# A change to a kernel

A Trainium2 kernel in raw Bass. Each change is traced through the code before it is run; then its result is given, and at the end why.

## The inputs

From the reference program:

~~~python
D_MODEL = 1024
BATCH = 1
SEQ = 512
DEPTH = 1
CHUNK = 64
Q_BLOCK = 128
N_MEM = 256
MIX_WIDTH = D_MODEL
FOX_WIDTH = MIX_WIDTH // 2
HGRN_WIDTH = MIX_WIDTH - FOX_WIDTH
FOX_HEAD_DIM = 64
FOX_HEADS = FOX_WIDTH // FOX_HEAD_DIM
HGRN_KEY_DIM = 128
HGRN_HEADS = HGRN_WIDTH // HGRN_KEY_DIM
HGRN_VAL_DIM = HGRN_WIDTH // HGRN_HEADS
X_HEADS = 4
X_HEAD_DIM = D_MODEL // X_HEADS
D_FF = 4 * D_MODEL
EPS = 1e-6
SPLITS = (FOX_WIDTH, FOX_WIDTH, FOX_WIDTH, FOX_HEADS, HGRN_WIDTH, HGRN_WIDTH, HGRN_WIDTH, HGRN_WIDTH)
IN_COLS = sum(SPLITS)
CONV_CH = D_MODEL
CONV_K = 31
D_INNER = 2 * D_MODEL
HEAD_DIM = 64
N_HEADS = D_INNER // HEAD_DIM
N_GROUPS = 8
HEADS_PER_GROUP = N_HEADS // N_GROUPS
D_STATE = 128
SSM_CONV_K = 4
XBC_CH = D_INNER + 2 * N_GROUPS * D_STATE
FFN_HIDDEN = ((8 * D_MODEL // 3 + 255) // 256) * 256
RMS_EPS = 1e-6
LN_EPS = 1e-5
OFF_Z = 2 * CONV_CH
OFF_XBC = OFF_Z + D_INNER
OFF_DT = OFF_XBC + XBC_CH
OFF_GATE = OFF_DT + N_HEADS
def setup_inputs(seed=0):
    out = dict(first_inputs(seed))
    for name, value in second_inputs(seed + 1).items():
        if name != "x":
            out[name + "_2"] = value
    return out
def setup_inputs(seed=0):
    import zlib
    import numpy as np
    out = dict(_drawn_inputs(seed))
    spreads = {}
    factors = {'hgrn_lb_logits': 7.492,
     'hgrn_norm_g': 4.696,
     'norm_x_g': 8.0,
     'norm_mem_g': 8.0,
     'gate_b_2': 8.0,
     'glu_b_2': 5.726,
     'conv_dw_b_2': 3.191,
     'conv_ln_b_2': 6.3,
     'conv_pw_b_2': 3.911,
     'ssm_conv_b_2': 2.914,
     'norm_ff_g': 8.0}
    for name, (base, spread) in spreads.items():
        noise = np.random.default_rng([zlib.crc32(name.encode()), seed]).standard_normal(out[name].shape)
        drawn = base * np.exp(spread * noise) if base else spread * noise
        out[name] = jnp.asarray(drawn.astype(out[name].dtype))
    for name, factor in factors.items():
        out[name] = (out[name] * factor).astype(out[name].dtype)
    return out
~~~

## The kernel

This version passes the check below. Parts that the changes do not touch are left out, as marked.

~~~python
from contextlib import ExitStack
import concourse.bass as bass
from concourse import mybir
import numpy as np
P = 128
S = 512
D = 1024
KT = D // P
TT = S // P
NMEM = 256
MT = NMEM // P
EPS = 1e-6
# ... lines 13 to 17 left out
FD = 64
# ... lines 19 to 21 left out
CONV_K = 31
SK = 4
GROUPS = 8
HPG = 4
NSH = GROUPS * HPG
FF2 = 2816
# ... lines 28 to 34 stand in the diff
I32 = mybir.dt.int32
ALU = mybir.AluOpType
ACT = mybir.ActivationFunctionType
AX_X = mybir.AxisListType.X
def stream():
    at, out = {}, []
    def add(name, items):
        at[name] = len(out)
# ... lines 43 to 55 left out
                 [("w1", KT * c + t) for t in range(KT)] + [("w2", t, c) for t in range(KT)]])
    add("dt", [("dt", 0)])
    add("glu", [x for t in range(KT) for x in (("val", t), ("glu", t))])
# ... lines 59 to 65 stand in the diff
    add("gconv", [("gconv", t) for t in range(KT)])
    add("pw", [("pw", t) for t in range(KT)])
    add("w_out2", [("w_out2", t) for t in range(KT)])
    f = 0
    for c, n in enumerate(CHUNK2):
        add(f"gu{c}", [x for t in range(n) for x in (("gate", f + t), ("up", f + t))])
# ... lines 72 to 76 left out
AT, STREAM = stream()
# ... lines 78 to 111 left out
ARENA = 15366
# ... lines 113 to 116 left out
def block_kernel(nc, xT, memT, weights, weights6, vectors, consts, scratch, spill, outT):
    with ExitStack() as ctx:
# ... lines 119 to 121 left out
        def sem(name):
            if name not in sems:
                sems[name] = ctx.enter_context(nc.semaphore(name))
            return sems[name]
# ... lines 126 to 137 left out
        std = sb("std", [P, S])
        sq = sb("sq", [P, 2, S])
        xt = sb("xt", [P, 2, S])
        small = sb("small", [P, 256])
        arena = sb("arena", [P, ARENA])
# ... lines 143 to 145 left out
        def carve(base, at, *shape):
            n = int(np.prod(shape))
            a = base[:, at[0]:at[0] + n]
            at[0] += n
            assert at[0] <= (ARENA if base is arena else 2 * KT * S), at[0]
            if len(shape) == 2:
                return a.rearrange("p (a b) -> p a b", a=shape[0])
            if len(shape) == 3:
                return a.rearrange("p (a b c) -> p a b c", a=shape[0], b=shape[1])
            return a
        bank = [ctx.enter_context(nc.psum_tensor(f"bank{s}", [P, S], F32)) for s in range(4)]
        work = [ctx.enter_context(nc.psum_tensor(f"work{s}", [P, S], F32)) for s in range(4)]
        def V(name, t=0, n=1):
            return vec[:, VOFF[name] + t:VOFF[name] + t + n]
        def C(name, t=0):
            return cst[:, COFF[name] + t * P:COFF[name] + (t + 1) * P]
        ones, ident, tri = C("ones"), C("ident"), C("tri")
# ... lines 163 to 169 left out
        at = [0]
# ... lines 171 to 176 left out
        at = [0]
# ... lines 178 to 180 left out
        at = [r1]
        fPT = carve(arena, at, 2, S)
        at = [r1 + HG * S]
        memk, memv = carve(arena, at, KT * NMEM), carve(arena, at, MT, D)
        at = [r4]
        fS = carve(arena, at, 4, S)
        at = [r1 + 2 * S]
        nfb = carve(arena, at, 2, S)
        at = [0]
        xqf, xP = carve(arena, at, KT * S), carve(arena, at, 4, NMEM)
        at = [r1]
        xPT = carve(arena, at, 2, MT, S)
        at = [0]
        VW = S + CONV_K - 1
        vpad = carve(arena, at, KT, VW)
        r5 = at[0]
        rawp = carve(arena, at, 2, S + SK - 1)
        xf = carve(arena, at, 4, S)
        xdt, xde, btok = carve(arena, at, TT, 2 * P), carve(arena, at, 3, 2 * P), carve(arena, at, 3, P)
        zs2 = carve(arena, at, 2, 2, S)
        cbm, Ab, Mm = carve(arena, at, S), carve(arena, at, 2, S), carve(arena, at, 2, S)
        Ss, acs = carve(arena, at, 3, P), carve(arena, at, S)
        staged = reset
        lev = cst[:, COFF["lev"]:COFF["lev"] + 2 * S]
# ... lines 205 to 211 stand in the diff
        def cv(t):
            return vpad[:, t, 0:S]
# ... lines 214 to 220 stand in the diff
        bank_free = [sem(f"bank_free{s}") for s in range(4)]
        wk_done = [sem(f"wk_done{s}") for s in range(4)]
        wk_free = [sem(f"wk_free{s}") for s in range(4)]
        x_ready, h_upd, sq_done, ssum_rdy = sem("x_ready"), sem("h_upd"), sem("sq_done"), sem("ssum_rdy")
# ... lines 225 to 237 left out
        uses, used = {}, [0] * 4
        def wait_full(eng, key):
            b, n = uses[key]
            eng.wait_ge(wk_done[b], n + 1)
            return work[b]
        def free(ins, key):
            ins.then_inc(wk_free[uses[key][0]], 1)
        def wait_read(eng, key):
            b, n = uses[key]
            eng.wait_ge(wk_free[b], n + 1)
        block = ctx.enter_context(nc.Block())
        @block.tensor
        def _(pe):
            mm, turn = nc.tensor.matmul, nc.tensor.transpose
            def strip(j, X, kts=range(KT), xn=None, i=None, per=4, w=S):
# ... lines 253 to 256 left out
                for n, k in enumerate(kts):
                    if xn is not None:
                        pe.wait_ge(x_ready, val(xn[n] + 1, i, KT))
# ... lines 260 to 262 left out
                    last = mm(bank[s][:, 0:w], lo, tile(X[0], k, w), start=False, stop=(n == len(kts) - 1))
                last.then_inc(strip_done, 1)
            def tiles_from(name, n=KT):
                return [XN[name] + k for k in range(n)]
            def work_bank(key, b):
                uses[key] = (b, used[b])
                if used[b]:
                    pe.wait_ge(wk_free[b], used[b])
                used[b] += 1
                return work[b]
            def norm(k, b=3):
                w = work_bank(("norm", k), b)
                pe.wait_ge(ssum_rdy, k + 1)
                mm(w[:, :], ones, ssum[:, :], start=True, stop=True).then_inc(wk_done[b], 1)
            def turn_tile(key, b, src, n=TT):
                w = work_bank(key, b)
                for c in range(n):
                    last = turn(w[:, c * P:(c + 1) * P], src[:, c * P:(c + 1) * P], ident)
                last.then_inc(wk_done[b], 1)
# ... lines 282 to 298 left out
            for t in range(HG):
                for l in range(LEVELS):
# ... lines 301 to 312 left out
                    for c in range(TT):
                        last = mm(w[:, c * P:(c + 1) * P], a[:, c * P:(c + 1) * P], b[:, c * P:(c + 1) * P],
                                  start=True, stop=True)
                    last.then_inc(wk_done[l % 2], 1)
# ... lines 317 to 321 left out
                for c in range(3):
                    last = mm(w[:, c * P:(c + 1) * P], hkt[:, c, :], hgi[:, c, t * P:(t + 1) * P],
                              start=True, stop=True)
                last.then_inc(wk_done[3], 1)
# ... lines 326 to 328 left out
                for c in range(TT):
                    last = mm(w[:, c * P:(c + 1) * P], hgi[:, c, t * P:(t + 1) * P], hattn[:, c * P:(c + 1) * P],
                              start=True, stop=(c == 0))
                    if c:
                        last = mm(w[:, c * P:(c + 1) * P], hS[:, c - 1, :], hZ[:, 2, c * P:(c + 1) * P],
                                  start=False, stop=True)
                last.then_inc(wk_done[2], 1)
                w = work_bank(("hn", t), 3)
                wait_read(pe, ("ho", t))
                mm(w[:, :], ones, sq[:, t % 2, :], start=True, stop=True).then_inc(wk_done[3], 1)
            def nf(hd):
# ... lines 340 to 342 left out
                mm(w[:, :], ident[0:FH, hd:hd + 1].broadcast_to([FH, P]), fneg[0:FH, :], start=True,
                   stop=True).then_inc(wk_done[2], 1)
            def fox_scores(u):
                hd, i = u // TT, u % TT
# ... lines 347 to 350 left out
                mm(w[:, i * P:(i + 1) * P], ident_bf[:, :], neg_bf[:, :], start=False, stop=True)\
                    .then_inc(wk_done[u % 2], 1)
            def fox_out(u):
                hd, i = u // TT, u % TT
# ... lines 355 to 358 left out
                for c in range(i + 1):
                    last = mm(work[3][po:po + FD, i * P:(i + 1) * P], fv[:, c, hd * FD:(hd + 1) * FD],
                              fPT[:, u % 2, c * P:(c + 1) * P], start=(c == 0), stop=(c == i))
                if u % 8 == 7:
                    last.then_inc(wk_done[3], 1)
# ... lines 364 to 395 left out
            def x_scores(u):
# ... lines 397 to 400 left out
                for c in range(2):
                    k = 2 * a + c
                    last = mm(w[:, 0:NMEM], xqf[:, k * S + i * P:k * S + (i + 1) * P],
                              memk[:, k * NMEM:(k + 1) * NMEM], start=(c == 0), stop=(c == 1))
                last.then_inc(wk_done[u % 2], 1)
            def x_out(k):
# ... lines 407 to 409 left out
                for c in range(MT):
                    last = mm(w[:, :], memv[:, c, k * P:(k + 1) * P], xPT[:, a % 2, c, :],
                              start=(c == 0), stop=(c == MT - 1))
                last.then_inc(wk_done[3], 1)
# ... lines 414 to 445 left out
            w = work_bank("dacs", 2)
            pe.wait_ge(sem("s_acs"), 1)
            for c in range(TT):
                turn(w[:, c * NSH:(c + 1) * NSH], xt[0:NSH, 1, c * P:(c + 1) * P], ident[0:NSH, 0:NSH])
# ... lines 450 to 455 stand in the diff
                    pe.wait_ge(sem("g_xf"), 4 * g + q + 1)
                    turn_tile(("x", g, q), q, x[q])
                pe.wait_ge(sem("g_xf"), 4 * g + 4)
                turn_tile(("b", g), 2, x[2], 3)
                w = work_bank(("cb", g), 3)
                for c in range(TT):
# ... lines 462 to 518 stand in the diff
                    norm(NORM["conv"])
                if n == 5:
# ... lines 521 to 528 left out
            for c, nt in enumerate(CHUNK2):
                if c == 0:
                    for n in range(2 * nt):
                        strip(AT["gu0"] + n, XA, xn=tiles_from("ffn") if n == 0 else None)
# ... lines 533 to 542 left out
        def _(sp):
# ... lines 544 to 565 left out
        def _(pool):
            def low(j):
# ... lines 568 to 616 stand in the diff
                pool.drain().then_inc(h_upd, 1)
            lows(AT["gu0"] + 4, NS)
        @block.scalar
        def _(act):
            act_ = nc.scalar.activation
            def high(j, i=None, per=4):
                act.wait_ge(raw_ready[j % 2], val(16 * (j // 2 + 1), i, 8 * per))
                act_(wh[j % 4][:, :], raw[j % 2][:, :], ACT.Copy)
                act_(wl[j % 4][:, :], raw[j % 2][:, :], ACT.Copy, scale=-1.0).then_inc(w_neg, 1)
            def step(j, i=None, per=4, last=False):
                if j + 4 < NS and not last:
                    act.wait_ge(strip_done, val(j + 1, i, per))
                    high(j + 4, i, per)
            def square(src, t, k, w=S):
                act.wait_ge(h_upd, k + 1)
                act_(sq[:, t % 2, 0:w], src, ACT.Square).then_inc(sq_done, 1)
            def high_tile(src, g, t, k, w=S):
                act.wait_ge(h_upd, k + 1)
                act_(tile(XA[0], t, w), src, ACT.Identity, scale=g).then_inc(hi_done, 1)
                act_(sq[:, t % 2, 0:w], src, ACT.Square).then_inc(sq_done, 1)
# ... lines 637 to 639 left out
            def eps_ap(e):
                return cst[:, COFF["eps"] + (0 if e == EPS else 1):COFF["eps"] + (0 if e == EPS else 1) + 1]
# ... lines 642 to 650 left out
            act_(neg_bf[:, :], C("neg"), ACT.Copy).then_inc(const_rdy, 1)
            root(NORM["in"])
            act.wait_ge(sem("lb_sub"), 1)
            act_(s_tmp[:, 4:12], s_tmp[:, 4:12], ACT.Exp).then_inc(sem("lb_exp"), 1)
# ... lines 655 to 657 left out
            for n in range(3 * HG):
                step(AT["hgrn"] + n)
                t = n % 4
                if n < 4:
                    act.wait_ge(sem("hg_raw"), n + 1)
                    act_(tile(hb, t), tile(hkk, t), ACT.Sigmoid)
                    act_(tile(hkk, t), tile(hkk, t), ACT.Sigmoid, scale=-1.0).then_inc(sem("hg_sig"), 1)
# ... lines 665 to 682 left out
            def level_exps(t, l):
# ... lines 684 to 687 left out
                act_(e[:, :, half:], e[:, :, half:], ACT.Exp).then_inc(sem("h_e"), 1)
            for t in range(HG):
                if t == 0:
                    level_exps(t, 1)
                for l in range(1, LEVELS):
# ... lines 693 to 702 left out
                    if t == 2 and l == 5:
                        act.wait_ge(sem("f_abs"), 1)
                        act_(xt[0:FH, 0, :], xt[0:FH, 0, :], ACT.Exp, scale=-1.0).then_inc(sem("f_exp"), 1)
# ... lines 706 to 709 left out
                act_(hE[:, 0, :], hE[:, 0, :], ACT.Exp).then_inc(sem("h_eb"), 1)
                act.wait_ge(sem("h_z"), 7 * t + LEVELS - 1)
                act_(hE[:, 1, :], tile(hb, t), ACT.Exp).then_inc(sem("h_eb"), 1)
# ... lines 713 to 725 left out
            def nf(hd):
                ps = wait_full(act, ("nf", hd))
# ... lines 728 to 789 left out
            for t in range(KT):
                act.wait_ge(sem("pre_x"), t + 1)
                act_(tile(XA[0], t), xt[:, t % 2, :], ACT.Copy).then_inc(hi_done, 1)
            step(AT["dt"])
            act.wait_ge(sem("s_abs"), 1)
            act_(xt[0:NSH, 0, :], xt[0:NSH, 0, :], ACT.Exp, scale=-1.0)
            act_(s_nea[0:NSH, :], V("a_log")[0:NSH, :], ACT.Exp).then_inc(sem("s_exp"), 1)
            act.wait_ge(sem("s_one"), 1)
            act_(xt[0:NSH, 1, :], xt[0:NSH, 1, :], ACT.Ln).then_inc(sem("s_exp"), 1)
            act.wait_ge(sem("s_acs"), 1)
            act.dma_start(scratch, acs[0:NSH, :]).then_inc(sem("acs_out"), 16)
            for n in range(2 * KT):
                j, t = AT["glu"] + n, n // 2
                step(j)
                if n % 2:
                    if t > 1:
                        act.wait_ge(sem("glu_v"), t - 1)
                    act.wait_ge(strip_done, j + 1)
# ... lines 808 to 817 stand in the diff
                ins.then_inc(bank_free[j % 4], 1)
            def group_in(g, k):
                j = AT["ssd", g, k]
# ... lines 821 to 823 left out
                if k < 4:
# ... lines 825 to 828 left out
                    leave(act_(r[:, SK - 1:], ps[:, :], ACT.Copy), j)
                    act.drain()
                    ct = [2 * g, 2 * g + 1, 16 + g, 24 + g][k]
                    act_(x, r[:, 0:S], ACT.Identity, bias=V("sc_b", ct), scale=V("sc_w", ct * SK))
                    act.drain().then_inc(sem("g_tap"), 1)
                else:
                    if g >= 2:
                        act.wait_ge(x_ready, x_of_group(g - 2) + 2)
                    leave(act_(zs2[:, g % 2, k - 4, :], ps[:, :], ACT.Silu), j)
                    act.drain().then_inc(sem("g_z"), 1)
                if 1 <= k <= 4:
                    act.wait_ge(sem("g_raw"), 4 * g + k)
                    if g >= 2:
                        act.wait_ge(sem("g_y"), 2 * g - 2)
                    act_(xfs[g % 2][k - 1], xt[:, (k - 1) % 2, :], ACT.Silu).then_inc(sem("g_xf"), 1)
# ... lines 844 to 859 stand in the diff
                if q:
# ... lines 861 to 867 stand in the diff
                act.wait_ge(strip_done, j + 1)
                if after:
                    act.wait_ge(*after)
                leave(act_(gates[t], bank[j % 4][:, :], ACT.Sigmoid, bias=V("gate_b", col + t)), j)
            act.wait_ge(sem("acs_out"), 16)
# ... lines 873 to 883 stand in the diff
                            if t:
                                act.wait_ge(sem("out0"), 16 * t)
                            leave(act_(staged, bank[j % 4][:, :], ACT.Copy), j)
                            act.drain().then_inc(sem("staged"), 1)
# ... lines 888 to 904 stand in the diff
                        y_square(g, 0)
                    elif k == 5 and g + 1 < GROUPS:
                        spread(2 * g + 2)
            y_square(GROUPS - 1, 1)
            act.wait_ge(sem("out0"), 16 * KT)
            act.dma_start(acc.rearrange("p (a b) -> p a b", a=KT), spill).then_inc(sem("acc_in"), 16)
            gate("gssm", KT, 6)
            group_root(GROUPS - 1)
            gate("gssm", KT, 7)
# ... lines 914 to 931 left out
            for t in range(KT):
                gate("gconv", 0, t, (sem("acc_g"), KT))
            act.drain().then_inc(sem("gates_s"), 1)
            for t in range(KT):
                step(AT["pw"] + t)
                act.wait_ge(sem("mixed"), t + 1)
                act_(tile(XA[0], t), tile(acc, t), ACT.Copy).then_inc(hi_done, 1)
            for n in range(KT):
# ... lines 940 to 942 left out
                if n == 0:
                    act.wait_ge(x_ready, XN["mix"] + KT)
# ... lines 945 to 953 left out
            for c, nt in enumerate(CHUNK2):
                turns = nt // 2
                with act.Fori(0, turns) as i:
                    for u in range(4):
                        step(AT[f"gu{c}"] + u, i)
                        if u % 2 == 0:
                            act.wait_ge(sem("ff_g"), i * 2 + (k + u // 2 + 1))
                            act_(sq[:, u // 2, :], xt[:, u // 2, :], ACT.Sigmoid).then_inc(sem("ff_s"), 1)
# ... lines 962 to 968 left out
        def _(dve):
            TTop, STT, TS = nc.vector.tensor_tensor, nc.vector.scalar_tensor_tensor, nc.vector.tensor_scalar
# ... lines 971 to 974 left out
            def leave(ins, j):
                ins.then_inc(bank_free[j % 4], 1)
            def split(src, X, k, w=S):
                copy(tile(X[0], k, w), src)
                dve.drain()
                TTop(tile(X[1], k, w), src, tile(X[0], k, w).bitcast(F32), ALU.subtract).then_inc(x_ready, 1)
# ... lines 981 to 987 left out
            def low_tile(src, g, t, name, w=S):
                dve.wait_ge(hi_done, HI[name] + t + 1)
                STT(tile(XA[1], t, w), src, g, tile(XA[0], t, w).bitcast(F32), ALU.mult, ALU.subtract)\
                    .then_inc(x_ready, 1)
# ... lines 992 to 1021 left out
            for n in range(3 * HG):
# ... lines 1023 to 1025 left out
                if 10 <= n <= 11:
                    dve.wait_ge(wk_done[t % 2], uses[("gi", t - 2)][1] + 1)
# ... lines 1028 to 1176 left out
            def fox_logits(u):
                hd, n = u // TT, (u % TT + 1) * P
                if u % TT == 0:
                    wait_read(dve, ("nf", hd))
                ps = wait_full(dve, ("fs", u))
                if u >= 4:
                    dve.wait_ge(wk_done[2], uses[("ft", u - 4)][1] + 1)
# ... lines 1184 to 1187 left out
            def mem_in_strip(n):
# ... lines 1189 to 1192 left out
                else:
                    t = n - KT
                    if t >= 2:
                        dve.wait_ge(wk_done[2], uses[("mv", t - 2)][1] + 1)
# ... lines 1197 to 1204 left out
            def split_work(key, k):
# ... lines 1206 to 1209 left out
                dve.drain().then_inc(x_ready, 1)
# ... lines 1211 to 1244 left out
            for u in range(XH * TT):
# ... lines 1246 to 1249 left out
                if u + 2 < XH * TT:
                    if u > 1:
                        dve.wait_ge(wk_done[2], uses[("xt", u - 2)][1] + 1)
# ... lines 1253 to 1294 left out
            def pre_low(t):
                dve.wait_ge(hi_done, HI["pre"] + t + 1)
                TTop(tile(XA[1], t), xt[:, t % 2, :], tile(XA[0], t).bitcast(F32), ALU.subtract).then_inc(x_ready, 1)
# ... lines 1298 to 1306 left out
            leave(TS(acs[0:NSH, :], ps[0:NSH, :], V("dt_b")[0:NSH, :], None, ALU.add), AT["dt"])
            dve.drain()
            STT(xt[0:NSH, 0, :], acs[0:NSH, :], -1.0, acs[0:NSH, :], ALU.mult, ALU.max)
            dve.drain().then_inc(sem("s_abs"), 1)
            one_plus(NSH, sem("s_exp"), sem("s_one"))
            log_one_plus(NSH, sem("s_exp"))
            STT(xt[0:NSH, 1, :], acs[0:NSH, :], 0.0, xt[0:NSH, 1, :], ALU.max, ALU.add)
            dve.drain()
            TS(acs[0:NSH, :], xt[0:NSH, 1, :], s_nea[0:NSH, :], -1.0, ALU.mult, ALU.mult)
            dve.drain()
# ... lines 1317 to 1335 stand in the diff
                ps = taken(j)
                v = vpad[:, t, CONV_K - 1:]
                leave(STT(v, ps[:, :], V("glu_b", t), sq[:, t % 2, :], ALU.add, ALU.mult), j)
# ... lines 1339 to 1344 stand in the diff
                dve.wait_ge(sem("g_tap"), 4 * g + k + 1)
                for tap in range(1, SK):
                    STT(x, rawp[:, k % 2, tap:tap + S], V("sc_w", ct * SK + tap), x, ALU.mult, ALU.add)
# ... lines 1348 to 1350 left out
            def heads(a):
                return a.rearrange("p c (h v) -> p c h v", h=2)
# ... lines 1353 to 1359 stand in the diff
                              dt.broadcast_to([P, TT, 2, 64]), ALU.mult), ("x", g, q))
                ps = wait_full(dve, ("cb", g))
# ... lines 1362 to 1388 stand in the diff
                free(STT(y, xfs[g % 2][q], V("dskip", 2 * g + q), ps[:, :], ALU.mult, ALU.add), ("y", g, q))
                dve.wait_ge(sem("g_z"), 2 * g + q + 1)
                dve.drain()
# ... lines 1392 to 1404 stand in the diff
                for q in range(2):
                    copy(tile(XB[0], 2 * (g % 4) + q), zs2[:, g % 2, q, :])
                dve.drain()
                for q in range(2):
                    k = 2 * (g % 4) + q
                    TTop(tile(XB[1], k), zs2[:, g % 2, q, :], tile(XB[0], k).bitcast(F32), ALU.subtract)\
                        .then_inc(x_ready, 1)
            ssm_y = std
            for g in range(-1, GROUPS):
                for k in range(6):
                    if g >= 0:
                        if k == 0:
# ... lines 1417 to 1438 stand in the diff
                dve.drain()
                TTop(ssum[:, :], ssum[:, :], cv(n), ALU.add)
# ... lines 1441 to 1471 left out
            for n in range(KT):
                dve.wait_ge(hi_done, HI["conv"] + n + 1)
                TTop(tile(XB[1], n), cv(n), tile(XB[0], n).bitcast(F32), ALU.subtract).then_inc(x_ready, 1)
            dve.wait_ge(sem("gates_s"), 2)
            def mix_low(n):
                dve.wait_ge(hi_done, HI["mix"] + n + 1)
                TTop(tile(XA[1], n), tile(acc, n), tile(XA[0], n).bitcast(F32), ALU.subtract).then_inc(x_ready, 1)
# ... lines 1479 to 1542 left out
def strip_of(w, n, k0=0, kn=KT):
    part = w[k0 * P:(k0 + kn) * P, n * P:(n + 1) * P]
    if part.shape[1] < P:
        part = np.pad(part, ((0, 0), (0, P - part.shape[1])))
# ... lines 1547 to 1551 left out
def lay_out(x):
# ... lines 1553 to 1556 left out
    part = {n: w_in[:, o[i]:o[i + 1]] for i, n in enumerate(["fq", "fk", "fv", "ff", "gq", "gf", "gi", "gg"])}
# ... lines 1558 to 1567 left out
    cols = {"mix_g": g["norm_mix_g"], "mem_g": g["norm_mem_g"], "x_g": g["norm_x_g"], "ff_g": g["norm_ff_g"],
# ... lines 1569 to 1574 left out
    cols = {k: columns(v) for k, v in cols.items()}
# ... lines 1576 to 1593 left out
~~~

## The check

Each version is built for the chip and then run in the instruction-level simulator with its race detector on. The run must end, and the outputs must be finite and agree with the reference within bounds. A version can fail by a data race, a semaphore race, a deadlock, NaN or inf, wrong values, a read of memory that it has not written, or a refusal by the build. The simulator fills memory that was never written with NaN and refuses most reads of bytes that still belong to an earlier tile.

## Change 1, to the kernel above

~~~diff
--- before.py
+++ after.py
@@ -28,7 +28,7 @@
 F2T = FF2 // P
 CHUNK2 = [8, 8, 6]
 STRIP = KT * P
-OUT0_AT = {2: [0], 3: [1, 2], 4: [3, 4], 5: [5, 6, 7]}
+OUT0_AT = {(5, 4): [0], (5, 5): [1, 2], (6, 0): [3, 4], (6, 1): [5], (6, 2): [6, 7]}
 F32 = mybir.dt.float32
 F32R = mybir.dt.float32r
 BF16 = mybir.dt.bfloat16
@@ -59,7 +59,7 @@
     for g in range(GROUPS):
         for k, item in enumerate(group_strips(g)):
             add(("ssd", g, k), [item])
-            for t in OUT0_AT.get(k, []) if g == 5 else []:
+            for t in OUT0_AT.get((g, k), []):
                 add(("out0", t), [("ssmout", t, 0)])
     add("gssm", [("gssm", t) for t in range(KT)])
     add("ssmout1", [("ssmout", t, 1) for t in range(KT)])
@@ -205,7 +205,7 @@
         xfs = [[lev[:, 0:S], lev[:, S:2 * S], acs, rstd[:, :]], [xf[:, n, :] for n in range(4)]]
         gates = [lev[:, 0:S], lev[:, S:2 * S], acs, rstd[:, :], zs2[:, 0, 0, :], zs2[:, 0, 1, :],
                  xt[:, 0, :], xt[:, 1, :]]
-        dacs = carve(arena, at, 2, TT, NSH)
+        dts, nacs = carve(arena, at, TT, NSH), carve(arena, at, TT, NSH)
         at = [r5]
         acc = carve(arena, at, KT * S)
         mu, rs2 = carve(arena, at, S), carve(arena, at, S)
@@ -214,7 +214,9 @@
         s_lb, s_oml, s_nea = small[:, 0:4], small[:, 4:8], small[:, 8:9]
         s_nm, s_rs, s_ri, s_eb = small[:, 16:20], small[:, 20:24], small[:, 28:32], small[:, 24:28]
         s_tmp = small[:, 32:64]
-        s_dte, s_dl = small[:, 64:72], small[:, 72:80]
+        s_gr = small[:, 64:68]
+        dte = small[:, 68:68 + 3 * NSH].rearrange("p (c h) -> p c h", c=3)
+        dl = small[:, 68 + 3 * NSH:68 + 5 * NSH].rearrange("p (c h) -> p c h", c=2)
         raw_ready = [sem(f"raw_ready{s}") for s in range(NRAW)]
         w_neg, strip_done = sem("w_neg"), sem("strip_done")
         w_lo = [sem(f"w_lo{s}") for s in range(4)]
@@ -450,6 +452,11 @@
                 last = turn(w[:, (TT + c) * NSH:(TT + c + 1) * NSH], acs[0:NSH, c * P:(c + 1) * P],
                             ident[0:NSH, 0:NSH])
             last.then_inc(wk_done[2], 1)
+            def last_rows():
+                w = work_bank("aend", 3)
+                wait_read(pe, "dacs")
+                mm(w[:, 0:3 * NSH], ident[:, P - 1:P].broadcast_to([P, P]), nacs[:, 0:3, :].rearrange("p c h -> p (c h)"),
+                   start=True, stop=True).then_inc(wk_done[3], 1)
             def group_turns(g):
                 x = xfs[g % 2]
                 for q in range(2):
@@ -462,57 +469,72 @@
                     last = mm(w[:, c * P:(c + 1) * P], x[2][:, c * P:(c + 1) * P], x[3][:, c * P:(c + 1) * P],
                               start=True, stop=True)
                 last.then_inc(wk_done[3], 1)
-            def pair_states(g, q):
-                w = work_bank(("st", g, q), 0)
+            def group_states(g):
                 wait_read(pe, ("b", g))
-                pe.wait_ge(sem("g_xde"), 2 * g + q + 1)
-                for c in range(3):
-                    last = mm(w[:, c * P:(c + 1) * P], btok[:, c, :], xde[:, c, q * P:(q + 1) * P],
-                              start=True, stop=True)
-                last.then_inc(wk_done[0], 1)
+                pe.wait_ge(sem("g_xde"), g + 1)
+                for q in range(2):
+                    w = work_bank(("st", g, q), q)
+                    for c in range(3):
+                        last = mm(w[:, c * P:(c + 1) * P], btok[:, c, :], xde[:, c, q * P:(q + 1) * P],
+                                  start=True, stop=True)
+                    last.then_inc(wk_done[q], 1)
             def pair_out(g, q):
-                w = work_bank(("y", g, q), 1)
+                w = work_bank(("y", g, q), q)
+                pe.wait_ge(sem("g_st"), 2 * g + q + 1)
                 pe.wait_ge(sem("g_cp"), 2 * g + q + 1)
-                pe.wait_ge(sem("g_ab"), 2 * g + q + 1)
-                for hh in range(2):
-                    o = w[hh * 64:(hh + 1) * 64, :]
-                    for c in range(TT):
-                        last = mm(o[:, c * P:(c + 1) * P], xdt[:, c, q * P + hh * 64:q * P + (hh + 1) * 64],
+                for c in range(TT):
+                    for hh in range(2):
+                        last = mm(w[hh * 64:(hh + 1) * 64, c * P:(c + 1) * P],
+                                  xdt[:, c, q * P + hh * 64:q * P + (hh + 1) * 64],
                                   Mm[:, hh, c * P:(c + 1) * P], start=True, stop=(c == 0))
-                        if c:
-                            last = mm(o[:, c * P:(c + 1) * P], Ss[:, c - 1, hh * 64:(hh + 1) * 64],
-                                      Ab[:, hh, c * P:(c + 1) * P], start=False, stop=True)
-                last.then_inc(wk_done[1], 1)
-            def group_norm(g):
+                    for hh in range(2 if c else 0):
+                        last = mm(w[hh * 64:(hh + 1) * 64, c * P:(c + 1) * P],
+                                  Ss[:, c - 1, hh * 64:(hh + 1) * 64],
+                                  Ab[:, hh, c * P:(c + 1) * P], start=False, stop=True)
+                last.then_inc(wk_done[q], 1)
+            def group_sums(g):
                 w = work_bank(("gn", g), 3)
                 pe.wait_ge(sem("g_sq"), g + 1)
-                mm(w[:, :], ones, sq[:, 0, :], start=True, stop=False)
-                mm(w[:, :], ones, sq[:, 1, :], start=False, stop=True).then_inc(wk_done[3], 1)
+                for c in range(TT):
+                    for q in range(2):
+                        last = mm(w[:, c:c + 1], sq[:, q, c * P:(c + 1) * P], ones[:, 0:1],
+                                  start=(q == 0), stop=(q == 1))
+                last.then_inc(wk_done[3], 1)
+            def group_spread(g):
+                w = work_bank(("gr", g), 3)
+                pe.wait_ge(sem("g_rr"), g + 1)
+                for c in range(TT):
+                    last = mm(w[:, c * P:(c + 1) * P], s_gr[:, c:c + 1].broadcast_to([P, P]), ident,
+                              start=True, stop=True)
+                last.then_inc(wk_done[3], 1)
             for g in range(-1, GROUPS):
                 for k in range(6):
                     if g + 1 < GROUPS:
                         strip(AT["ssd", g + 1, k], XA)
-                        for t in OUT0_AT.get(k, []) if g == 4 else []:
+                        for t in OUT0_AT.get((g + 1, k), []):
                             strip(AT["out0", t], XB, xn=tiles_from("y0") if t == 0 else None)
                     else:
                         strip(AT["gssm"] + k, XA)
                     if g < 0:
+                        if k == 0:
+                            last_rows()
                         continue
                     if k == 0:
                         group_turns(g)
                     elif k == 1:
-                        pair_states(g, 0)
+                        group_states(g)
                         if g:
-                            group_norm(g - 1)
+                            group_sums(g - 1)
                     elif k == 2:
                         pair_out(g, 0)
-                    elif k == 3:
-                        pair_states(g, 1)
+                    elif k == 3 and g:
+                        group_spread(g - 1)
                     elif k == 5:
                         pair_out(g, 1)
             strip(AT["gssm"] + 6, XA)
-            group_norm(GROUPS - 1)
+            group_sums(GROUPS - 1)
             strip(AT["gssm"] + 7, XA)
+            group_spread(GROUPS - 1)
             for n in range(KT):
                 strip(AT["ssmout1"] + n, XB, xn=tiles_from("y1") if n == 0 else None)
                 if n == 2:
@@ -568,49 +590,14 @@
                 w = weights[j] if j < NS_FULL else weights6[j - NS_FULL]
                 pool.wait_ge(w_neg, j + 1)
                 pool.dma_start(wl[j % 4][:, 0:w.shape[1]], w, accum_op=ALU.add).then_inc(w_lo[j % 4], 16)
-            first = (AT["ssd", 0, 0] + 4) // 4 * 4
-            for j in range(first):
-                low(j)
             if LAST_BLOCK == 1:
+                for j in range(AT["dt"]):
+                    low(j)
                 return
-            def decays(g, q):
-                n, hd = 2 * g + q, 4 * g + 2 * q
-                a4 = Ab.rearrange("p h (c l) -> p h c l", c=TT)
-                acol = dacs[:, 1, :, hd:hd + 2].rearrange("p c (h o) -> p h c o", o=1)
-                pool.wait_ge(sem("spread"), 16 * (n + 1))
-                if n == 0:
-                    wait_read(pool, "dacs")
-                sub = nc.gpsimd.tensor_tensor
-                sub(s_dte.rearrange("p (h c o) -> p h c o", h=2, o=1), a4[:, :, :, P - 1:P], acol, ALU.subtract)
-                pool.drain().then_inc(sem("g_dte"), 1)
-                sub(Mm.rearrange("p h (c l) -> p h c l", c=TT), a4, acol.broadcast_to([P, 2, TT, P]), ALU.subtract)
-                pool.drain()
-                nc.gpsimd.tensor_scalar(Mm[:, :, :], Mm[:, :, :], 0.0, None, ALU.min)
-                pool.drain().then_inc(sem("g_seg"), 1)
-            def decayed_c(g, q):
-                pool.wait_ge(sem("g_exp"), 3 * (2 * g + q) + 3)
-                pool.wait_ge(sem("g_xf"), 4 * g + 4)
-                c = xfs[g % 2][3].rearrange("p (a b) -> p a b", a=1)
-                nc.gpsimd.tensor_tensor(Ab[:, :, :], Ab[:, :, :], c.broadcast_to([P, 2, S]), ALU.mult)
-                pool.drain().then_inc(sem("g_ab"), 1)
-            j = first
-            for g in range(-1, GROUPS):
-                for k in range(6):
-                    at_slot = AT["ssd", g + 1, k] if g + 1 < GROUPS else AT["gssm"] + k
-                    at_slot += len(OUT0_AT.get(k, [])) if g == 4 else 0
-                    if k in (1, 4) and g >= 0:
-                        decayed_c(g, k // 3)
-                    while j <= at_slot + 4:
-                        low(j)
-                        j += 1
-                    if k == 5 and g + 1 < GROUPS:
-                        decays(g + 1, 0)
-                    if k == 2 and g >= 0:
-                        decays(g, 1)
             def lows(j, end):
                 for n in range(j, end):
                     low(n)
-            lows(j, AT["gu0"] + 4)
+            lows(0, AT["gu0"] + 4)
             for n in range(KT):
                 pool.wait_ge(sem("post_x"), n + 1)
                 nc.gpsimd.tensor_tensor(tile(h, n), tile(h, n), xt[:, n % 2, :], ALU.add)
@@ -808,10 +795,11 @@
                     act_(sq[:, t % 2, :], bank[j % 4][:, :], ACT.Sigmoid, bias=V("glu_b", KT + t))
                     act.drain().then_inc(bank_free[j % 4], 1)
             ps = wait_full(act, "dacs")
-            free(act_(dacs.rearrange("p a b c -> p (a b c)"), ps[:, 0:2 * TT * NSH], ACT.Copy), "dacs")
+            act_(dts.rearrange("p b c -> p (b c)"), ps[:, 0:TT * NSH], ACT.Copy)
+            free(act_(nacs.rearrange("p b c -> p (b c)"), ps[:, TT * NSH:2 * TT * NSH], ACT.Copy, scale=-1.0), "dacs")
             def spread(n):
                 if n:
-                    act.wait_ge(wk_done[1], uses[("y", (n - 1) // 2, (n - 1) % 2)][1] + 1)
+                    act.wait_ge(wk_done[(n - 1) % 2], uses[("y", (n - 1) // 2, (n - 1) % 2)][1] + 1)
                 act.dma_start(Ab[:, :, :], scratch[2 * n:2 * n + 2, :].partition_broadcast(P))\
                     .then_inc(sem("spread"), 16)
             def leave(ins, j):
@@ -844,16 +832,20 @@
             def x_of_group(g):
                 return XN["y0" if g < 4 else "y1"] + 2 * (g % 4)
             def exps(g, q):
-                n = 2 * g + q
-                act.wait_ge(sem("g_dte"), n + 1)
-                act_(s_dte, s_dte, ACT.Exp).then_inc(sem("g_exp"), 1)
-                act.wait_ge(sem("g_seg"), n + 1)
-                act_(Mm[:, :, :], Mm[:, :, :], ACT.Exp).then_inc(sem("g_exp"), 1)
-                a4 = Ab.rearrange("p h (c l) -> p h c l", c=TT)
-                act_(s_dl.rearrange("p (h c o) -> p h c o", h=2, o=1), a4[:, :, :, P - 1:P], ACT.Exp)
+                n, hd = 2 * g + q, 4 * g + 2 * q
+                act.wait_ge(sem("spread"), 16 * (n + 1))
+                for hh in range(2):
+                    for c in range(TT):
+                        ins = act_(Mm[:, hh, c * P:(c + 1) * P], Ab[:, hh, c * P:(c + 1) * P], ACT.Exp,
+                                   bias=nacs[:, c, hd + hh:hd + hh + 1])
+                ins.then_inc(sem("g_exp"), 1)
                 act.drain()
-                act_(Ab[:, :, :], Ab[:, :, :], ACT.Exp)
-                act.drain().then_inc(sem("g_exp"), 1)
+                act_(Ab[:, :, :], Ab[:, :, :], ACT.Exp).then_inc(sem("g_exp"), 1)
+            def chunk_ends():
+                ps = wait_full(act, "aend")
+                act.wait_ge(sem("s_dte"), 1)
+                act_(dl.rearrange("p c h -> p (c h)"), ps[:, NSH:3 * NSH], ACT.Exp, scale=-1.0)
+                free(act_(dte.rearrange("p c h -> p (c h)"), dte.rearrange("p c h -> p (c h)"), ACT.Exp), "aend")
             def y_square(g, q):
                 act.wait_ge(sem("g_y"), 2 * g + q + 1)
                 ins = act_(sq[:, q, :], zs2[:, g % 2, q, :], ACT.Square)
@@ -861,7 +853,7 @@
                     ins.then_inc(sem("g_sq"), 1)
             def group_root(g):
                 ps = wait_full(act, ("gn", g))
-                free(act_(std[:, :], ps[:, :], ACT.Sqrt, bias=eps_ap(EPS), scale=1.0 / (2 * P)), ("gn", g))
+                free(act_(s_gr, ps[:, 0:TT], ACT.Sqrt, bias=eps_ap(EPS), scale=1.0 / (2 * P)), ("gn", g))
             def gate(name, col, t, after=None):
                 j = AT[name] + t
                 step(j)
@@ -873,11 +865,16 @@
             spread(0)
             for g in range(-1, GROUPS):
                 for k in range(6):
-                    if k == 3 and g >= 0:
-                        exps(g, 1)
+                    if g >= 0:
+                        if k == 1:
+                            exps(g, 0)
+                        elif k == 2 and g:
+                            group_root(g - 1)
+                        elif k == 4:
+                            exps(g, 1)
                     if g + 1 < GROUPS:
                         group_in(g + 1, k)
-                        for t in OUT0_AT.get(k, []) if g == 4 else []:
+                        for t in OUT0_AT.get((g + 1, k), []):
                             j = AT["out0", t]
                             step(j)
                             act.wait_ge(strip_done, j + 1)
@@ -888,17 +885,16 @@
                             act.wait_ge(sem("staged"), t + 1)
                             act.dma_start(spill[:, t, :], staged).then_inc(sem("out0"), 16)
                     else:
-                        gate("gssm", KT, k, (sem("g_y"), 13 + k) if k < 2 else (x_ready, x_of_group(6) + 2))
+                        gate("gssm", KT, k, (sem("g_y"), 13 + min(k, 1)) if k < 4 else (x_ready, x_of_group(6) + 2))
                     if g < 0:
+                        if k == 1:
+                            chunk_ends()
                         continue
                     if k == 0:
                         if g:
                             y_square(g - 1, 1)
-                        exps(g, 0)
                         ps = wait_full(act, ("b", g))
                         free(act_(btok[:, :, :], blocks(ps[:, 0:3 * P]), ACT.Copy), ("b", g))
-                    elif k == 1 and g:
-                        group_root(g - 1)
                     elif k == 2:
                         spread(2 * g + 1)
                     elif k == 4:
@@ -1317,19 +1313,21 @@
             nc.vector.tensor_tensor_scan(acs[0:NSH, :], reset[0:NSH, :], acs[0:NSH, :], 0.0, ALU.mult, ALU.add)
             dve.drain().then_inc(sem("s_acs"), 1)
             def depthwise(part):
-                t, first = part // 4, CONV_K - 1 - part % 4 * 8
+                t, first = part // 8, CONV_K - 1 - part % 8 * 4
                 v, c = vpad[:, t, :], ssum[:, :]
-                if part % 4 == 0:
+                if part % 8 == 0:
                     TS(c, v[:, CONV_K - 1:], V("dw_w", t * CONV_K + CONV_K - 1), V("dw_b", t), ALU.mult, ALU.add)
-                for k in range(min(first, CONV_K - 2), max(first - 8, -1), -1):
+                for k in range(min(first, CONV_K - 2), max(first - 4, -1), -1):
                     dve.drain()
                     STT(v[:, 0:S] if k == 0 else c, v[:, k:k + S], V("dw_w", t * CONV_K + k), c, ALU.mult, ALU.add)
                 dve.drain()
-            parts = iter(range(4 * KT))
-            glu_parts = [0, 2, 1, 2, 1, 2, 1, 1]
-            dw_slots = {(g, k): 1 for g in range(GROUPS) for k in (3, 5)}
-            dw_slots |= {(4, 2): 1, (4, 3): 2, (4, 4): 1, (4, 5): 4}
-            assert sum(glu_parts) + sum(dw_slots.values()) == 4 * KT
+            parts = iter(range(8 * KT))
+            glu_parts = [2, 3, 3, 3, 4, 3, 3, 3]
+            dw_slots = {(-1, k): 1 for k in range(6)}
+            dw_slots |= {(g, k): n for g in range(GROUPS) for k, n in ((3, 1), (5, 2))}
+            for at_slot, n in (((4, 4), 1), ((4, 5), 2), ((5, 0), 2), ((5, 1), 1), ((5, 2), 2), ((7, 0), 1), ((7, 1), 1)):
+                dw_slots[at_slot] = dw_slots.get(at_slot, 0) + n
+            assert sum(glu_parts) + sum(dw_slots.values()) == 8 * KT
             for t in range(KT):
                 j = AT["glu"] + 2 * t
                 dve.wait_ge(bank_free[(j + 1) % 4], (j + 1) // 4 + 1)
@@ -1339,6 +1337,11 @@
                 dve.drain().then_inc(sem("glu_v"), 1)
                 for _ in range(glu_parts[t]):
                     depthwise(next(parts))
+            def chunk_ends():
+                ps = wait_full(dve, "aend")
+                TTop(dte.rearrange("p c h -> p (c h)"), nacs[:, 0:3, :].rearrange("p c h -> p (c h)"),
+                     ps[:, 0:3 * NSH], ALU.subtract)
+                dve.drain().then_inc(sem("s_dte"), 1)
             def convolve(g, k):
                 ct = [2 * g, 2 * g + 1, 16 + g, 24 + g][k]
                 x = xt[:, k % 2, :]
@@ -1353,7 +1356,7 @@
             def group_tokens(g):
                 for q in range(2):
                     ps = wait_full(dve, ("x", g, q))
-                    dt = dacs[:, 0, :, 4 * g + 2 * q:4 * g + 2 * q + 2].rearrange("p c (h o) -> p c h o", o=1)
+                    dt = dts[:, :, 4 * g + 2 * q:4 * g + 2 * q + 2].rearrange("p c (h o) -> p c h o", o=1)
                     if g == 0:
                         wait_read(dve, "dacs")
                     free(TTop(heads(xdt[:, :, q * P:(q + 1) * P]), ps[:, :].rearrange("p (c h v) -> p c h v", c=TT, h=2),
@@ -1362,27 +1365,33 @@
                 free(TTop(blocks(cbm), blocks(ps[:, :]),
                           tri.rearrange("p (a b) -> p a b", a=1).broadcast_to([P, TT, P]), ALU.mult), ("cb", g))
                 dve.drain()
-            def to_end(g, q):
-                dve.wait_ge(sem("g_exp"), 3 * (2 * g + q) + 1)
-                TTop(heads(xde[:, :, q * P:(q + 1) * P]), heads(xdt[:, 0:3, q * P:(q + 1) * P]),
-                     s_dte.rearrange("p (h c o) -> p c h o", h=2, o=1)[:, 0:3].broadcast_to([P, 3, 2, 64]), ALU.mult)
+            def to_end(g):
+                if g == 0:
+                    wait_read(dve, "aend")
+                TTop(xde.rearrange("p c (h v) -> p c h v", h=HPG), xdt[:, 0:3, :].rearrange("p c (h v) -> p c h v", h=HPG),
+                     dte[:, :, HPG * g:HPG * (g + 1)].rearrange("p c (h o) -> p c h o", o=1).broadcast_to([P, 3, HPG, 64]),
+                     ALU.mult)
                 dve.drain().then_inc(sem("g_xde"), 1)
             def products(g, q):
                 n = 2 * g + q
-                dve.wait_ge(sem("g_exp"), 3 * n + 2)
-                TTop(Mm[:, :, :], Mm[:, :, :], cbm.rearrange("p (a b) -> p a b", a=1).broadcast_to([P, 2, S]), ALU.mult)
+                dve.wait_ge(sem("g_exp"), 2 * n + 1)
+                STT(Mm[:, :, :], Mm[:, :, :], 1.0, cbm.rearrange("p (a b) -> p a b", a=1).broadcast_to([P, 2, S]),
+                    ALU.min, ALU.mult)
+                dve.wait_ge(sem("g_exp"), 2 * n + 2)
+                c = xfs[g % 2][3].rearrange("p (a b) -> p a b", a=1)
+                TTop(Ab[:, :, :], Ab[:, :, :], c.broadcast_to([P, 2, S]), ALU.mult)
+                dve.drain().then_inc(sem("g_cp"), 1)
+            def states(g, q):
                 ps = wait_full(dve, ("st", g, q))
-                dve.wait_ge(sem("g_exp"), 3 * n + 3)
                 copy(Ss[:, 0, :], ps[:, 0:P])
                 for c in (1, 2):
                     dve.drain()
-                    dl = s_dl.rearrange("p (h c) -> p h c", h=2)[:, :, c:c + 1].broadcast_to([P, 2, 64])
-                    TTop(Ss[:, c, :].rearrange("p (h v) -> p h v", h=2),
-                         Ss[:, c - 1, :].rearrange("p (h v) -> p h v", h=2), dl, ALU.mult)
-                    dve.drain()
-                    ins = TTop(Ss[:, c, :], Ss[:, c, :], ps[:, c * P:(c + 1) * P], ALU.add)
+                    for hh in range(2):
+                        hd = 4 * g + 2 * q + hh
+                        ins = STT(Ss[:, c, hh * 64:(hh + 1) * 64], Ss[:, c - 1, hh * 64:(hh + 1) * 64],
+                                  dl[:, c - 1, hd:hd + 1], ps[:, c * P + hh * 64:c * P + (hh + 1) * 64], ALU.mult, ALU.add)
                 free(ins, ("st", g, q))
-                dve.drain().then_inc(sem("g_cp"), 1)
+                dve.drain().then_inc(sem("g_st"), 1)
             def pair_out(g, q):
                 ps = wait_full(dve, ("y", g, q))
                 y = ssm_y[:, :]
@@ -1392,13 +1401,16 @@
                 z = zs2[:, g % 2, q, :]
                 TTop(z, y, z, ALU.mult)
                 dve.drain().then_inc(sem("g_y"), 1)
+            def group_recip(g):
+                wait_read(dve, ("gn", g))
+                nc.vector.reciprocal(s_gr, s_gr)
+                dve.drain().then_inc(sem("g_rr"), 1)
             def group_out(g):
-                wait_read(dve, ("gn", g))
-                nc.vector.reciprocal(std[:, :], std[:, :])
-                dve.drain()
+                ps = wait_full(dve, ("gr", g))
                 for q in range(2):
                     z = zs2[:, g % 2, q, :]
-                    STT(z, z, V("ssm_g", 2 * g + q), std[:, :], ALU.mult, ALU.mult)
+                    ins = STT(z, z, V("ssm_g", 2 * g + q), ps[:, :], ALU.mult, ALU.mult)
+                free(ins, ("gr", g))
                 dve.drain()
                 if g == 4:
                     dve.wait_ge(strip_done, AT["out0", KT - 1] + 1)
@@ -1417,22 +1429,27 @@
                             if g:
                                 pair_out(g - 1, 1)
                             group_tokens(g)
-                            to_end(g, 0)
+                            to_end(g)
                         elif k == 1:
                             products(g, 0)
+                            states(g, 0)
                         elif k == 2:
                             if g:
-                                group_out(g - 1)
-                            to_end(g, 1)
-                        elif k == 3:
+                                group_recip(g - 1)
                             pair_out(g, 0)
-                        elif k == 4:
-                            products(g, 1)
-                        for _ in range(dw_slots.get((g, k), 0)):
-                            depthwise(next(parts))
+                            states(g, 1)
+                        elif k == 3 and g:
+                            group_out(g - 1)
                     if g + 1 < GROUPS and (k < 3 or k == 4):
                         convolve(g + 1, min(k, 3))
+                    if k == 4 and g >= 0:
+                        products(g, 1)
+                    if (g, k) == (-1, 0):
+                        chunk_ends()
+                    for _ in range(dw_slots.get((g, k), 0)):
+                        depthwise(next(parts))
             pair_out(GROUPS - 1, 1)
+            group_recip(GROUPS - 1)
             group_out(GROUPS - 1)
             copy(ssum[:, :], cv(0))
             for n in range(1, KT):
~~~

### Trace

1. Hunks in order.
- `OUT0_AT` is re-keyed by (g, k), and `stream()` follows it.
- `dacs` becomes `dts` and `nacs`; `s_gr`, `dte` and `dl` are placed in `small`.
- PE: `last_rows` (bank 3), `group_states` (banks 0, 1), `pair_out` (bank q), `group_sums` and `group_spread` (bank 3).
- Pool: the decay arithmetic is removed and `low` remains.
- ACT: negated copy, biased `exps`, `chunk_ends`, small `group_root`, moved slots, gate waits.
- DVE: eight depthwise parts per tile, `chunk_ends`, one `to_end`, `products` split from `states`, `group_recip`, `group_out` reading PSUM.

2. Space. Arena words: vpad 8*542 = 4336, rawp 1030 -> 5366, xf 2048 -> 7414, xdt 1024 -> 8438, xde 768 -> 9206, btok 384 -> 9590, zs2 2048 -> 11638, cbm 512 -> 12150, Ab and Mm 2048 -> 14198, Ss 384 -> 14582, acs 512 -> 15094, dts and nacs 256 -> 15350. That is under 15366, and the old `dacs` was also 256. In `small`, `dl` ends at 68 + 160 = 228, under 256. The printed names there (up to column 64) do not overlap. Other users, if any, are left out.

3. Chunk ends. `last_rows` has lhsT[k,m] = ident[k,127], so out[m] = nacs[127] = -a_end. DVE forms nacs - ps = a_end - a_s, which is the old exponent. ACT takes exp(-ps[NSH:3*NSH]) for chunks 1 and 2, and `states` reads `dl[:, c - 1]` for c = 1, 2. That agrees. Both engines read this bank, but ACT waits `s_dte`, which follows DVE's drain, and frees the bank afterwards. The first reader, `to_end(0)`, has `wait_read(dve, "aend")`; `dl` precedes `dte` on ACT's in-order queue. No cycle: PE issues it at (-1,0), DVE reads it there after `convolve(0,0)`, and ACT reaches it at (-1,1).

4. Removed Pool waits: `spread`, `g_exp`, `g_xf` and `dacs`. `exps` now has `act.wait_ge(sem("spread"), 16 * (n + 1))`. DVE reads C at `xfs[g % 2][3]` without a `g_xf` wait; is it ordered? `group_tokens` waits for cb(g), which PE issues after `g_xf` 4g+4. `nacs` is written by ACT itself, with drains between. `products` on DVE waits for `g_exp` 2n+2 before it multiplies Ab; hence every removed wait has a replacement.

5. Mm and Ab reuse. For n = 0, `exps(0,0)` waits spread 16 and increments `g_exp` to 1 and 2; `products` waits for exactly 2n+1 and 2n+2. n = 7 gives 15 and 16, n = 15 gives 31 and 32. `spread(n)` waits on the y use of `wk_done[(n - 1) % 2]`, matching the new y bank. `exps(n)` follows that DMA, so Mm's PE readers are done too. `act.drain()` separates reading Ab from overwriting it.

6. Banks 0 and 1 per group: x, st, y. The frees are `group_tokens` (k0), `states(g,0)` at k1 and `states(g,1)` at k2, and `pair_out` at k2 and at the next k0. PE y0 at k2 needs st0 freed, `g_st` 2g+1 and `g_cp` 2g+1, all from DVE k1. PE y1 at k5 needs 2g+2 of each, from DVE k2 and k4. `states(g,1)` overwrites Ss after DVE's `pair_out(g,0)` waited for PE's y0. x1 of the next group waits on the k0 `pair_out(g,1)`, whose matmuls came at k5. No cycle appears.

7. Interleaved halves in y: output partitions 0-63 and 64-127. The Trainium skill's PSUM page limits the first-matmul clear to the bank and quadrants written, so the second half's start does not clear the first half's bits. Within one half each column chunk closes before the next starts. The sums survive.

8. Bank 3: cb(g), gn(g-1), gr(g-1). ACT squares (k0), PE sums (k1), ACT root (k2), DVE reciprocal (k2), PE spread (k3), DVE `group_out` (k3). For g = 1: `g_sq` 1, `g_rr` 1; for the last, 8 and 8. The sum puts position m of chunk c in w[m,c]; the spread multiplies the broadcast column by ident, giving out[m,n] = s_gr[n,c]. The next root waits on gn(g), which PE issues after gr(g-1), so s_gr is not overwritten early. `group_out` has one PSUM input, as does the new `states` STT. These operands are legal.

9. out0. Key (5,4) runs at g = 4, k = 4, after `group_out(3)` at (4,3). Its last strip is at (6,2), running at g = 5, k = 2. `group_out(4)` at (5,3) waits for that strip before replacing XB. Stream, PE and ACT use the same key. ACT's zs2 write for group g+1 at k4 waits on `group_out(g-1)` at DVE k3, reachable first.

10. Gates at g = 7. Tile 0 waits `g_y` 13; tiles 1 to 3 wait 14, which covers both dskip readers of group 6 and the C reader. Tiles 4 and 5 wait for `group_out(6)` at (7,3). The `acc_in` DMA follows `y_square(7,1)`, hence `g_y` 16 and the last xf and xdt readers.

11. Depthwise: glu sum 2+3+3+3+4+3+3+3 = 24. Slots are 6 + 24 + 10 = 40, total 64. Cumulative glu parts 2, 5, 8, 11, 15, 18, 21, 24 never exceed 8(t+1). Part 0 covers taps 30..27, part 1 26..23, part 7 2..0. All 31 occur once, each dependent step behind a drain. `ssum` has no other printed writer in that span.

12. Range of the exponent. Formerly a min with 0 preceded Exp; now Exp runs first and `ALU.min` with 1.0 follows. For l < s the argument is positive and can grow to a whole chunk's decay; above about 88 fp32 gives inf. Then min(inf, 1) = 1 and cbm holds a zero there, so the product is finite; for l >= s the value is at most 1 anyway. The outputs stay finite. Whether an intermediate inf occurs depends on dt and a_log draws that are left out.

13. Pool: `lows(0, AT["gu0"] + 4)` keeps every `w_neg` wait, and the range continues into the later loop. Its only removed work has moved to ACT and DVE.

14. Weighing: no ordering, count, shape or value fault is found in the printed lines. The riskiest new access is Exp before the clamp; `ALU.min, ALU.mult` closes it for outputs, leaving an intermediate infinity as residual risk. The riskiest ordering is DVE's read of C, closed by the wait for cb(g). The forecast is that the version should pass.

Verdict before the run: it passes the check (chance of passing: 71 in 100).

### Result

The version produced NaN or inf.

~~~text
NonfiniteError: dt.float32@arena_set+12278:[[15366, 128], [1, 128]]_acted has 49 nonfinite elements, 0.299072265625%
~~~

## Trying a fix

Step 12 found it: Exp runs before the clamp. Offset 12278 is 12150 + 128, the input `Ab[:, 0, P:2 * P]` of a biased Exp in `exps`; 49 of its 128 * 128 results are nonfinite. The exponent needs its bound before Exp; Relu on ACT supplies it.

~~~diff
--- before.py
+++ after.py
@@ -797,5 +797,5 @@
             ps = wait_full(act, "dacs")
             act_(dts.rearrange("p b c -> p (b c)"), ps[:, 0:TT * NSH], ACT.Copy)
-            free(act_(nacs.rearrange("p b c -> p (b c)"), ps[:, TT * NSH:2 * TT * NSH], ACT.Copy, scale=-1.0), "dacs")
+            free(act_(nacs.rearrange("p b c -> p (b c)"), ps[:, TT * NSH:2 * TT * NSH], ACT.Copy), "dacs")
             def spread(n):
                 if n:
@@ -837,14 +837,15 @@
                 for hh in range(2):
                     for c in range(TT):
-                        ins = act_(Mm[:, hh, c * P:(c + 1) * P], Ab[:, hh, c * P:(c + 1) * P], ACT.Exp,
-                                   bias=nacs[:, c, hd + hh:hd + hh + 1])
-                ins.then_inc(sem("g_exp"), 1)
+                        act_(Mm[:, hh, c * P:(c + 1) * P], Ab[:, hh, c * P:(c + 1) * P], ACT.Relu,
+                             bias=nacs[:, c, hd + hh:hd + hh + 1], scale=-1.0)
                 act.drain()
+                act_(Mm[:, :, :], Mm[:, :, :], ACT.Exp, scale=-1.0).then_inc(sem("g_exp"), 1)
                 act_(Ab[:, :, :], Ab[:, :, :], ACT.Exp).then_inc(sem("g_exp"), 1)
             def chunk_ends():
                 ps = wait_full(act, "aend")
                 act.wait_ge(sem("s_dte"), 1)
-                act_(dl.rearrange("p c h -> p (c h)"), ps[:, NSH:3 * NSH], ACT.Exp, scale=-1.0)
-                free(act_(dte.rearrange("p c h -> p (c h)"), dte.rearrange("p c h -> p (c h)"), ACT.Exp), "aend")
+                act_(dl.rearrange("p c h -> p (c h)"), ps[:, NSH:3 * NSH], ACT.Exp)
+                free(act_(dte.rearrange("p c h -> p (c h)"), dte.rearrange("p c h -> p (c h)"), ACT.Exp, scale=-1.0),
+                     "aend")
             def y_square(g, q):
                 act.wait_ge(sem("g_y"), 2 * g + q + 1)
~~~

Relu forms max(a_s - a_l, 0), and Exp with scale -1.0 then sees no positive argument. `nacs` now holds a_s, so `dl` drops its negation and `dte` gains one. The drain orders Relu before both in-place Exps, and `g_exp` still rises twice. No space is added. The main risks are a sign slip and a later fault that the early stop hid. Chance of passing: 85 in 100.

The patched version passed the check.

The passing run confirms that the unbounded Exp was the fault and the check found no second one behind it; the version was not run on a chip. The patch cures the fault: no positive argument reaches that Exp. It gives up the single ACT pass per block, adding a whole-`Mm` Exp behind the Relus. `ALU.min` with 1.0 in `products` is now redundant, and `nacs`, which holds a_s, is misnamed.

## Why change 1 failed

The check lists NaN or inf as a failure of its own, and the message shows that it tests an activation's result, not only the outputs. Before the change, `tensor_scalar` on Pool with 0.0 and `ALU.min` bounded the exponent ahead of Exp.

On a chip, min(inf, 1) would give 1 and the zero of `tri` in `cbm` would clear it, so likely only the checker objects (not run).

The trace in hindsight. Step 12 went wrong in its weighing. It derived the overflow, "above about 88 fp32 gives inf", then rested on "The outputs stay finite", which holds but is not all that is checked. The check does not limit "NaN or inf" to the outputs.

Step 12 also left the question open on the `dt` and `a_log` draws. They are not printed, yet the code had a separate `ALU.min` with 0.0 placed before Exp, and the change's own `ALU.min` with 1.0 makes sense only if Exp can exceed 1. A sum over 127 steps of dt times exp(a_log) passes 88 once the average step is about 0.7.

Step 14 repeats the error: it counts the intermediate infinity as only a residual risk and forecasts a pass. A clamp in `products` acts after the activation result has been checked. These counts hold on recount: the arena total of 15350, `dl` ending at 228, 24 + 40 = 64 depthwise parts, and two `g_exp` increments per pair, which the patched version keeps.

To carry over. When a change moves a clamp from before an exponential to after it, bound the exponential's argument over the masked half too. If it can pass about 88 in fp32 and intermediates are checked, forecast inf even where later arithmetic removes it.
